# A change to a kernel

A Trainium2 kernel in raw Bass. Each change is traced through the code before it is run; then its result is given, and at the end why.

## The inputs

From the reference program:

~~~python
D_MODEL = 2048
BATCH = 1
SEQ = 256
DEPTH = 2
GRID_W = 64
CTX_LEN = 256
Q_BLOCK = 128
ROPE_THETA = 10000.0
EPS = 1e-6
ALPHA = (2 * DEPTH) ** 0.25
BETA = (8 * DEPTH) ** -0.25
N_EVEN = (DEPTH + 1) // 2
N_ODD = DEPTH // 2
CONV_WIDTH = D_MODEL // 2
CONV_SIZE = 3
MLA_HEADS = D_MODEL // 256
MLA_Q_RANK = 512
MLA_KV_RANK = 512
MLA_NOPE = 128
MLA_ROPE = 64
MLA_V = 128
MIX_EVEN = CONV_WIDTH + MLA_HEADS * MLA_V
EVEN_IN = 3 * CONV_WIDTH + MLA_Q_RANK + MLA_KV_RANK + MLA_ROPE + MIX_EVEN
GQA_HEAD_DIM = 128
GQA_HEADS = D_MODEL // GQA_HEAD_DIM
GQA_KV_HEADS = GQA_HEADS // 4
GQA_GROUP = GQA_HEADS // GQA_KV_HEADS
MIX_ODD = GQA_HEADS * GQA_HEAD_DIM
ODD_IN = MIX_ODD + 2 * GQA_KV_HEADS * GQA_HEAD_DIM + MIX_ODD
DEPTH_2 = 1
W_BRANCH = D_MODEL // 2
N_BRANCH = 3
NA_HEADS = 16
NA_HEAD_DIM = W_BRANCH // NA_HEADS
NA_WIN_H = 8
NA_WIN_W = 16
POOL_WINDOWS = (2, 4, 8, 16)
POOL_GROUPS = len(POOL_WINDOWS)
POOL_GROUP_DIM = W_BRANCH // POOL_GROUPS
RWKV_LORA = 64
def setup_inputs(seed=0):
    out = dict(first_inputs(seed))
    for name, value in second_inputs(seed + 1).items():
        if name != "x":
            out[name + "_2"] = value
    return out
def setup_inputs(seed=0):
    import zlib
    import numpy as np
    out = dict(_drawn_inputs(seed))
    spreads = {}
    factors = {'ctx': 8.0,
     'c_ctx': 4.717,
     'b_mod': 8.0,
     'a_q_norm': 8.0,
     'a_w_qb': 8.0,
     'a_kv_norm': 8.0,
     'a_w_kvb': 4.69,
     'c_w_in': 3.213,
     'c_q_norm': 8.0,
     'c_k_norm': 8.0,
     'c_w_out': 3.177,
     'norm_g_2': 3.87,
     'b_mod_2': 3.977,
     'na_rpb_2': 200.0,
     'pool_scale_2': 14.931,
     'rw_w2_2': 8.0,
     'rw_k_k_2': 128.843,
     'rw_k_a_2': 4.744,
     'rw_lnx_g_2': 64.0,
     'rw_lnx_b_2': 200.0}
    for name, (base, spread) in spreads.items():
        noise = np.random.default_rng([zlib.crc32(name.encode()), seed]).standard_normal(out[name].shape)
        drawn = base * np.exp(spread * noise) if base else spread * noise
        out[name] = jnp.asarray(drawn.astype(out[name].dtype))
    for name, factor in factors.items():
        out[name] = (out[name] * factor).astype(out[name].dtype)
    return out
~~~

## The kernel

This version passes the check below. Parts that the changes do not touch are left out, as marked.

~~~python
import math
from contextlib import ExitStack
import concourse.bass as bass
from concourse import mybir
F32 = mybir.dt.float32
ALU = mybir.AluOpType
ACT = mybir.ActivationFunctionType
AX = mybir.AxisListType.X
ds = bass.ds
P = 128
D = 2048
SEQ = 256
W = D // 2
KD = D // P
# ... lines 15 to 26 left out
HG = 4
# ... lines 28 to 31 left out
    for dst, src in pairs:
# ... lines 33 to 39 left out
class FirstMods:
    def __init__(self, nc, st, name, w, x_sources, vectors):
        self.nc, self.name = nc, name
        self.src = w.rearrange("(p k) n -> p k n", p=P)
# ... lines 44 to 49 left out
        self.bias = st.enter_context(nc.sbuf_tensor(f"{name}_bias", [P, 2 * KD], F32))
# ... lines 51 to 60 left out
        for n, src in enumerate(self.x_sources):
# ... lines 62 to 66 left out
    def run(self, ident, cond_tile, turned, cols, norm_cols, load_next, wait_zeros):
# ... lines 68 to 71 left out
        with ExitStack() as st:
# ... lines 73 to 76 left out
            rows_cleared, pick_ready, vec_turned, x_turned, read, copied, cols_turned, cols_ready = [
                nc.alloc_semaphore(f"{name}_{s}") for s in names]
# ... lines 79 to 121 left out
            def _(v):
# ... lines 123 to 132 left out
                for g in range(0, n_groups, 2):
                    v.wait_ge(x_turned, g + 1)
                    to, ps = x_group(g)
                    v.tensor_copy(to, ps).then_inc(x_evicted[0], 1)
                v.wait_ge(x_evicted[1], n_groups // 2)
                for c in range(self.n_chunks):
# ... lines 139 to 141 left out
                    for who in range(2):
                        last = v.tensor_tensor(cols[:, who * 48 + 4 * c:who * 48 + 4 * c + 4], col_ps[c % 2][:, who:8:2],
# ... lines 144 to 151 left out
            def _(act):
                for g in range(1, n_groups, 2):
                    act.wait_ge(x_turned, g + 1)
                    to, ps = x_group(g)
# ... lines 156 to 381 left out
def attention(nc, name, ident, loops, heads, q_tiles, parts, q_src, k_src, v_src, dv, out,
# ... lines 383 to 385 left out
    kv = 1 if shared_k else heads
# ... lines 387 to 395 left out
    with ExitStack() as st:
# ... lines 397 to 408 left out
        ps = [st.enter_context(nc.psum_tensor(f"{name}_ps{b}", [P, NCH], F32)) for b in range(8)]
# ... lines 410 to 587 left out
    def __init__(self, nc, st, name, cond, chunks, n_buffers, n_pieces, n_acc=2):
        self.cond, self.chunks, self.NB, self.NP, self.KP, self.NA = cond, chunks, n_buffers, n_pieces, KD // n_pieces, n_acc
# ... lines 590 to 631 left out
class ModRows:
    def __init__(self, nc, st, name, ident, jobs, n_cols_jobs, banks, turned_rows, part):
        self.ident, self.jobs, self.n_cols_jobs, self.banks, self.turned_rows = ident, jobs, n_cols_jobs, banks, turned_rows
# ... lines 635 to 639 left out
        self.made, self.summed, self.copied, self.rows_loaded, self.added, self.turned, self.taken = [
            nc.alloc_semaphore(f"{name}_{s}") for s in ("made", "summed", "copied", "rows_loaded", "added", "turned", "taken")]
# ... lines 642 to 650 left out
        src = self.jobs[j][0]
# ... lines 652 to 655 left out
        for n, (rows, biases, out, factor) in enumerate(self.turned_rows):
# ... lines 657 to 683 left out
    def take(self, v):
# ... lines 685 to 689 left out
        for n, (rows, biases, out, factor) in enumerate(self.turned_rows):
            v.wait_ge(self.turned, n + 1)
            src = self.banks[2 + n][:, 0:64].rearrange("p (c x) -> p c x", c=2)
            to = out.rearrange("p (c x) -> p c x", c=2)
# ... lines 694 to 711 left out
NH, HD = 16, 64
F_A, F_B, F_K, F_BH, F_KH, F_WC, F_V, F_R, F_AV = range(9)
# ... lines 714 to 755 left out
def mix_latents(nc, name, proj, I, rw, outlet):
    mixed, feat = rw["mixed"], rw["feat"]
# ... lines 758 to 795 left out
def mix_context(nc, name, proj, I, rw, last_job):
    mixed, feat = rw["mixed"], rw["feat"]
# ... lines 798 to 831 left out
PAIR_LOADS = ((0, 0), (0, 1), (1, 0), (1, 1), (1, 2), (1, 3), (0, 2), (0, 3))
class Store:
    def __init__(self, nc, st, jobs, n_slots):
        self.jobs, self.NS = jobs, n_slots
        self.pair = [isinstance(j[0], tuple) for j in jobs]
# ... lines 837 to 843 left out
        self.slot = [st.enter_context(nc.sbuf_tensor(f"store_w{s}", [P, KD // 4, NCH], F32)) for s in range(n_slots)]
        self.w_loaded = [nc.alloc_semaphore(f"store_w_loaded{s}") for s in range(n_slots)]
        self.quarter_read, self.tile_done, self.piece_read, self.piece_made = [
            nc.alloc_semaphore(f"store_{s}") for s in ("quarter_read", "tile_done", "piece_read", "piece_made")]
# ... lines 848 to 889 left out
    def load(self, sp, end):
        for i in range(self.issued, min(end, len(self.loads))):
            n, q = self.loads[i]
            if self.pair[n]:
                side, q = PAIR_LOADS[q]
# ... lines 895 to 907 left out
    def quarter(self, i):
        return self.slot[i % self.NS]
# ... lines 910 to 927 left out
class Ring:
# ... lines 929 to 932 left out
        self.pair = [isinstance(job[0], tuple) for job in jobs]
# ... lines 934 to 957 left out
        product, n, j = self.claims[m - self.NB]
        if product == "tile":
            wait_tile_taken(self.first[n] + j)
        elif product in (1, 5):
# ... lines 962 to 970 left out
    def units(self, pe, n):
# ... lines 972 to 974 left out
        for q in range(4):
            i = self.store.load_of[self.base + n] + q
            self.store.wait_quarter(pe, i)
            for j, tb in enumerate(tbs):
                out = self.out(self.first[n] + j)
                for k in range(kq):
                    lhs = act_tile(q * kq + k, tb)
                    if len(tbs) == 1:
                        to, first, last = self.thirds(out)[(q * kq + k) % 3], q * kq + k < 3, q * kq + k >= KT - 3
                    else:
                        to, first, last = out, q == 0 and k == 0, q == 3 and k == kq - 1
# ... lines 986 to 1006 left out
        for product in PAIR_ORDER:
# ... lines 1008 to 1089 left out
        before = sum(len(job[1]) * (job[0].shape[0] // P) for job in self.jobs[:n])
# ... lines 1091 to 1136 left out
        if self.made is not None and product in self.STEPS:
            pe.wait_ge(self.made, (self.STEPS.index(product) + 1) * len(self.low))
def project_pairs(nc, name, store, outlet, inputs, projections, side, n_banks=8):
# ... lines 1140 to 1200 left out
def project(nc, name, store, outlet, act_tile, projections, side, n_banks=8):
    with ExitStack() as st:
# ... lines 1203 to 1205 left out
        thirds = [[st.enter_context(nc.sbuf_tensor(f"{name}_third{n}{r}", [2, NCH], F32)) for r in range(3)]
# ... lines 1207 to 1245 left out
def out_norm_pairs(nc, name, store, outlet, ident, mixed, mixed_buffer, rows_t, turned_in, spare, w_out, x_src, x_dst, gate_rows, gate_bias,
                   gain, bias, scale, shift, projections, side, rms=False):
    with ExitStack() as st:
# ... lines 1249 to 1275 left out
        before = outlet.take(sum(n_out))
        tp = [st.enter_context(nc.psum_tensor(f"{name}_tp{b}", [P, NCH], F32)) for b in range(4)]
        (pe_done, dve_done, act_done, vec_loaded, gate_made, centred, squared, varied, rooted, turned) = [
            nc.alloc_semaphore(f"{name}_{s}") for s in (
# ... lines 1280 to 1334 left out
        def after(eng, who, *item):
            eng.wait_ge(sem_of[who], place[who, item])
# ... lines 1337 to 1399 left out
        def _(v):
# ... lines 1401 to 1415 left out
            def sum_(what, n):
# ... lines 1417 to 1428 left out
                x, tb, side = result(what, n)
# ... lines 1430 to 1434 left out
                v.scalar_tensor_tensor(zt(tb)[:, cols[c]], zt(tb)[:, cols[c]], ALPHA, y, ALU.mult, ALU.add,
                                       accum_out=stat[tb][:, c:c + 1]).then_inc(dve_done, 1)
# ... lines 1437 to 1450 left out
            def norm(tb):
# ... lines 1452 to 1464 left out
                v.scalar_tensor_tensor(zt(tb)[:, :], zt(tb)[:, :], s[:, 13:14], affine[:, 1, :], ALU.mult,
                                       ALU.add).then_inc(dve_done, 1)
            def rms_(tb):
# ... lines 1468 to 1477 left out
                v.tensor_scalar(turn_source(tb)[:, :], zt(tb)[:, :], s[:, 21:22], None, ALU.mult).then_inc(dve_done, 1)
            def mixed_(tb):
# ... lines 1480 to 1482 left out
                last.then_inc(dve_done, 1)
            def turn(tb):
# ... lines 1485 to 1489 left out
                last.then_inc(dve_done, 1)
# ... lines 1491 to 1517 left out
        def _(act):
# ... lines 1519 to 1546 left out
            def mixed_(tb):
# ... lines 1548 to 1550 left out
                last.then_inc(act_done, 1)
            def turn(tb):
# ... lines 1553 to 1559 left out
                last.then_inc(act_done, 1)
# ... lines 1561 to 1566 left out
            def copy(t):
# ... lines 1568 to 1572 left out
                act.activation(stage[i % 4][:, :w.shape[1]], g.out(t), ACT.Copy).then_inc(act_done, 1)
                after(act, "act", "copy", t)
                outlet.store(act, i, dst(tbs[j]), w.shape[1])
            def store_result(what, n):
                if n < NO:
                    return
                x, tb, side = result(what, n)
# ... lines 1580 to 1618 left out
def features_and_project(nc, name, store, outlet, ident, proj, I, C, rw, act_tile, projections, mix, pool_w, pool_scale, pooled_to):
    feat, bonus = rw["feat"], rw["bonus"]
    G, GD, HALF = 4, W // 4, W // 2
    with ExitStack() as st:
# ... lines 1623 to 1636 left out
        ps = [st.enter_context(nc.psum_tensor(f"{name}_ps{b}", [P, HALF], F32)) for b in range(4)]
# ... lines 1638 to 1640 left out
        (lora_w_loaded, vec_loaded, sums_loaded, lora_turned, lora_ready, pre_done, pre_biased, gates_ready, sums_done, exps_ready,
         feats_done, pool_loaded, scale_loaded, pooled, diffed, mapped, scaled, pool_stored, copied) = [
            nc.alloc_semaphore(f"{name}_{s}") for s in (
# ... lines 1644 to 1651 left out
        chunks = (slice(0, HD), slice(HD, P))
# ... lines 1653 to 1693 left out
        def _(pe):
            def lora_(n):
                pe.wait_ge(lora_loaded[n % 2], 16 * (n // 2 + 1))
                pe.transpose(ps[2][:, 0:P], lora[n % 2][:, :], ident).then_inc(lora_turned, 1)
# ... lines 1698 to 1734 left out
            def products():
# ... lines 1736 to 1740 left out
            run = {"lora": lora_, "pre": pre, "sums": sums_, "pool": pool_, "map": map_}
# ... lines 1742 to 1813 left out
        def _(act):
# ... lines 1815 to 1843 left out
            def pool_(a):
                act.wait_ge(pooled, a + 1)
                act.activation(diff[:, :, :], pp[:, :, :], ACT.Copy).then_inc(diffed, 1)
# ... lines 1847 to 1855 left out
            run = {"lora": lora_, "pre": pre, "sums": sums_, "pool": pool_, "copy": copy}
# ... lines 1857 to 1860 left out
        def _(pool):
# ... lines 1862 to 1889 left out
            def store(i):
# ... lines 1891 to 1893 left out
                pool.dma_start(feat[d, 0:6, rows, cs].rearrange("f t c -> t f c"), outs[d][:, 0:6, :]).then_inc(stored[d], 16)
                if n < 2:
                    pool.dma_start(feat[d, F_R, rows, cs], outs[d][:, 6, :]).then_inc(stored[d], 16)
# ... lines 1897 to 1925 left out
def latents_and_project(nc, name, store, outlet, ident, sources, scale, projections, side, sources_of):
    WL, KL = 512, 4
    with ExitStack() as st:
        def sb(n, shape):
            return st.enter_context(nc.sbuf_tensor(f"{name}_{n}", shape, F32))
        turned = sb("turned", [P, 8 * WL])
# ... lines 1932 to 1956 left out
        def _(pe):
# ... lines 1958 to 1964 left out
            def products():
# ... lines 1966 to 2027 left out
def attend_and_project(nc, name, store, outlet, ident, plan, scale, dv, act_tile, projections, lead, last_source, first=None,
                       mod_jobs=None, rows_t=None, conv_src=None, inputs=None):
    with ExitStack() as st:
# ... lines 2031 to 2045 left out
        (filled, turn_copied, scored, maxed, exped, p_copied, summed, scaled, zeroed, masked, mask_loaded, copied, gated,
         conv_loaded) = [
            nc.alloc_semaphore(f"{name}_{s}") for s in (
# ... lines 2049 to 2052 left out
        rows = ModRows(nc, st, f"{name}_rows", ident, *mod_jobs[0:2], sc + tp, mod_jobs[2],
                       [rows_t[:, 2 * s:2 * s + 2, W:D] for s in range(2)]) if mod_jobs else None
# ... lines 2055 to 2172 left out
        def _(pe):
# ... lines 2174 to 2212 left out
            def products():
# ... lines 2214 to 2342 left out
        def _(act):
# ... lines 2344 to 2348 left out
            def prob_(u):
                m = use_of["prob", u]
                act.wait_ge(filled, m + 1)
                act.activation(prob_t[u % 2][:, :units[u].n], tp[m % 2][:, :units[u].n], ACT.Copy).then_inc(p_copied, 1)
# ... lines 2353 to 2376 left out
            def result(what, n):
                w, tbs, func, dst = projections[n]
                x, tb, side = result_of[what]
# ... lines 2380 to 2407 left out
        def _(pool):
# ... lines 2409 to 2415 left out
            def mask(n):
# ... lines 2417 to 2421 left out
                for a in plan.biases(n):
                    last = pool.tensor_tensor(a, a, plan.mask, ALU.add)
# ... lines 2424 to 2551 left out
class Stream:
    def __init__(self, nc, st, name, store, outlet, act_tile, projections):
# ... lines 2554 to 2558 left out
        self.ps = [st.enter_context(nc.psum_tensor(f"{name}_ps{r}", [P, NCH], F32)) for r in range(2)]
# ... lines 2560 to 2591 left out
    def sum_halves(self, v, t):
# ... lines 2593 to 2596 left out
        v.tensor_tensor(self.stage(t), self.stage(t), self.ps[1][:, :], ALU.add).then_inc(self.summed, 1)
    def evict(self, act, t):
# ... lines 2599 to 2601 left out
        act.activation(self.stage(t), self.stage(t), func or ACT.Copy).then_inc(self.evicted, 1)
        act.wait_ge(self.evicted, t + 1)
        self.outlet.store(act, self.out_of + t, dst(tbs[j]))
def rwkv_scan(nc, name, store, outlet, ident, C, rw, act_tile, projections, yo, y_stored):
    feat, scan = rw["feat"], rw["scan"]
    GW = HG * HD
    with ExitStack() as st:
# ... lines 2609 to 2612 left out
        raw = [sb(f"raw{s}_", [P, 9, GW]) for s in range(2)]
        ft = sb("ft", [P, 8, P])
        at, akt, rbt, rkt = [sb(n, [P, HG, HD]) for n in ("at", "akt", "rbt", "rkt")]
        lt = sb("lt", [P, N_LEVELS, HG, HD])
        tm, tmt, y1 = sb("tm", [P, HG, HD]), sb("tmt", [P, HG, HD]), sb("y1", [P, HG, HD])
        tz = sb("tz", [P, HG, P])
        pm, m0, q = sb("pm", [P, HG, HD]), sb("m0", [P, HG, HD]), sb("q", [P, HG, HD])
        dg, m = sb("dg", [P, HG, HD]), sb("m", [P, HG, HD])
        first = [tmt[0], q[1]]
        ps = [st.enter_context(nc.psum_tensor(f"{name}_ps{d}", [P, 3, NCH], F32)) for d in range(2)]
        tables = nc.alloc_semaphore(f"{name}_tables")
        raw_loaded = [[nc.alloc_semaphore(f"{name}_raw_loaded{d}{s}") for s in range(2)] for d in range(2)]
        pe_done, dve_done, act_done, pool_done = [
            [nc.alloc_semaphore(f"{name}_{s}{d}") for d in range(2)] for s in ("pe_done", "dve_done", "act_done", "pool_done")]
        gemm_side = Stream(nc, st, f"{name}_g", store, outlet, act_tile, projections)
        block = st.enter_context(nc.Block(no_gpsimd_drain=True))
        groups = NH // HG
        steps = [([2, 3, 0, 1][s], [3, 2, 1, 0][s], s >= 2) for s in range(4)]
        rounds = [(g, s) for g in range(groups) for s in range(4)]
        levels = range(1, N_LEVELS + 1)
        def stages(eng, lat):
            return {
# ... lines 2635 to 2641 stand in the diff
        sem_of = {"pe": pe_done, "dve": dve_done, "act": act_done, "pool": pool_done}
        total = {e: sum(len(stages(e, s[2])) for s in steps) for e in sem_of}
        def after(eng, d, who, g, s, stage):
            n = sum(len(stages(who, x[2])) for x in steps[:s]) + stages(who, steps[s][2]).index(stage) + 1
            eng.wait_ge(sem_of[who][d], g * total[who] + n)
# ... lines 2647 to 2649 left out
        share = {"products": 10, "av": 1, "turned": 3, "tz": 3, "half": 5, "level": 5}
# ... lines 2651 to 2657 left out
        def mask(d, i):
            return masks[:, d, i, :].unsqueeze(1).broadcast_to([P, HG, HD])
        def quarter(d, b, o):
            return ps[d][:, b, o * GW:(o + 1) * GW].rearrange("p (h c) -> p h c", c=HD)
        chunks = [slice(0, HD), slice(HD, P)]
        def turned_chunk(d, c):
# ... lines 2664 to 2671 stand in the diff
            return masks[:, d, i, :].unsqueeze(1).unsqueeze(1).broadcast_to([P, 2, HG // 2, HD])
# ... lines 2673 to 2682 stand in the diff
                sp.dma_start(masks[c, :, :, :], C["masks"][:, :, c, c].rearrange("d i s t -> s d i t")).then_inc(tables, 16)
                sp.dma_start(eye2[c, :], C["ident"][c, c]).then_inc(tables, 16)
            def load(n, piece):
                g, s = rounds[n]
                tf, tr, lat = steps[s]
                fs = slice(2 * piece, min(2 * piece + 2, 8 if lat else 7))
                for d in range(2):
                    if n >= 2 and piece == 0:
# ... lines 2691 to 2696 stand in the diff
            for n in range(2):
                for piece in range(N_PIECES):
                    load(n, piece)
            gemm_side.load_after(sp, 0)
            for n in range(2, len(rounds)):
                for piece, stage in enumerate(PACE):
                    g, s = rounds[n - 1]
# ... lines 2704 to 2709 left out
        def _(pe):
# ... lines 2711 to 2713 left out
            def turned(d, g, s, lat):
                loaded(pe, d, g, s)
                if (g, s) != (0, 0):
                    g0, s0 = rounds[4 * g + s - 1]
                    after(pe, d, "dve", g0, s0, "m2")
                    after(pe, d, "act", g0, s0, "y" if steps[s0][2] else "outer")
                for j, f in enumerate((F_A, F_B, F_K, F_R)[:4 if lat else 3]):
                    for p in range(2):
                        mm = pe.transpose(turned_tiles(d, j // 2)[:, 2 * (j % 2) + p, :],
                                          raw[s % 2][d][:, f, p * P:(p + 1) * P], ident)
                mm.then_inc(pe_done[d], 1)
            def inner(d, o, x, y):
                for hp in range(0, HG, 2):
                    for h, to in ((hp, 0), (hp + 1, 1), (hp, 1), (hp + 1, 0)):
# ... lines 2728 to 2735 stand in the diff
                inner(d, AT, 1, 0)
                mm = inner(d, AK, 2, 0)
                if lat:
                    inner(d, RK, 2, 3)
                    mm = inner(d, RB, 1, 3)
                mm.then_inc(pe_done[d], 1)
            def av_(d, g, s, lat):
                after(pe, d, "dve", g, s, "ak")
                for h in range(HG):
                    for c in chunks:
                        mm = pe.matmul(quarter(d, 1, 0)[c, h, :], akt[d][c, h, :],
                                       raw[s % 2][d][c, F_V, h * HD:(h + 1) * HD], start=True, stop=True)
                mm.then_inc(pe_done[d], 1)
            def half(k):
                def f(d, g, s, lat):
# ... lines 2751 to 2756 left out
                    mm.then_inc(pe_done[d], 1)
                return f
            def level(k):
                def f(d, g, s, lat):
                    after(pe, d, "dve", g, s, f"y{k}")
                    after(pe, d, "act", g, s, f"tt{k - 1}")
                    for h in range(HG):
                        for c in range(2):
                            at_ = turned_chunk(d, c)
                            mm = pe.matmul(quarter(d, 0, 0)[chunks[c], h, :], y1[d][at_, h, :], tmt[d][at_, h, :], start=True, stop=True)
                    mm.then_inc(pe_done[d], 1)
                return f
            def tz_(d, g, s, lat):
                after(pe, d, "act", g, s, f"tt{N_LEVELS}")
                for h in range(HG):
                    for c in chunks:
                        x = raw[s % 2][d][c, F_A:F_AV + 1:F_AV - F_A, h * HD:(h + 1) * HD]
                        mm = pe.matmul(turned_tiles(d, 0)[c, h, :], tmt[d][c, h, :], x, start=True, stop=True)
                mm.then_inc(pe_done[d], 1)
            def outer(d, g, s, lat):
                after(pe, d, "act", g, s, "tz")
# ... lines 2778 to 2822 stand in the diff
                run[f"half{k}"], run[f"level{k}"] = half(k), level(k)
            unit = gemm_side.units(pe)
            for _n in range(units_by(0)):
                next(unit)
            for i, (g, s, stage, d) in enumerate(visits):
                run[stage](d, g, s, steps[s][2])
# ... lines 2829 to 2831 left out
        def _(v):
            v.wait_ge(tables, 64)
            eye = eye2[:, :].unsqueeze(1).broadcast_to([P, HG, HD])
            def ft_(d, g, s, lat):
                after(v, d, "pe", g, s, "turned")
                v.tensor_copy(ft[d][:, 0:4, :], turned_tiles(d, 0)).then_inc(dve_done[d], 1)
            def at_(d, g, s, lat):
# ... lines 2839 to 2843 left out
                v.sem_inc(dve_done[d], 1)
            def t0(d, g, s, lat):
                after(v, d, "pool", g, s, "eye")
                v.transpose(tm[d][:, :, :], first[d][:, :, :]).then_inc(dve_done[d], 1)
            def ak(d, g, s, lat):
                v.tensor_tensor(by_parity(akt[d]), product(d, AK), mask_by_parity(d, STRICT), ALU.mult).then_inc(dve_done[d], 1)
            def y_(k):
                def f(d, g, s, lat):
                    after(v, d, "pe", g, s, f"half{k}")
                    v.tensor_tensor(y1[d][:, :, :], quarter(d, 2, 0), eye, ALU.add).then_inc(dve_done[d], 1)
                return f
            def t_(k):
                def f(d, g, s, lat):
                    after(v, d, "pe", g, s, f"level{k}")
                    v.transpose(tm[d][:, :, :], quarter(d, 0, 0)).then_inc(dve_done[d], 1)
                return f
# ... lines 2860 to 2880 stand in the diff
                if s == 0:
                    v.drain()
                    for d in range(2):
                        v.memset(m[d][:, :, :], 0.0)
                    v.drain()
                names = stages("dve", steps[s][2])
                order = [("ft", 0), ("ft", 1), ("at", 0), ("at", 1), ("ak", 0), ("t0", 0), ("ak", 1), ("t0", 1)]
                order += [(stage, d) for stage in names[4:] for d in range(2)]
                for stage, d in order:
                    while t < tiles_by(visit_of[(g, s, made_by.get(stage, stage), d)]):
# ... lines 2891 to 2896 left out
        def _(act):
            def copies(name_of_product, pairs, turned_first=None):
                def f(d, g, s, lat):
                    if name_of_product:
                        after(act, d, "pe", g, s, name_of_product)
                    if turned_first:
                        after(act, d, "dve", g, s, turned_first)
                    for dst, src in pairs(d, lat, raw[s % 2][d]):
                        act.activation(dst, src, ACT.Copy)
                    act.drain()
                    act.sem_inc(act_done[d], 1)
                return f
# ... lines 2909 to 2924 stand in the diff
                    return [(tmt[d][:, :, :], src)]
                return [(tmt[d][chunks[1 - c], :, :], src[chunks[c]]) for c in range(2)]
            run["tt0"] = copies(None, lambda d, lat, x: swapped(d, first[d][:, :, :]) if d == 1 else [], "t0")
            for k in levels[:-1]:
                run[f"tt{k}"] = copies(f"level{k}", lambda d, lat, x: swapped(d, quarter(d, 0, 0)), f"t{k}")
            run[f"tt{N_LEVELS}"] = copies(f"level{N_LEVELS}", lambda d, lat, x: [(tmt[d][:, :, :], quarter(d, 0, 0))])
            t = 0
            for g, s in rounds:
                for stage in stages("act", steps[s][2]):
                    for d in range(2):
                        while t < tiles_by(max(0, visit_of[(g, s, {"ft": "turned", "rb_rk": "products", "tt0": "products"}.get(stage, stage.replace("tt", "level")), d)] - 6)):
# ... lines 2936 to 2941 left out
        def _(pool):
            pool.wait_ge(tables, 64)
            eye = eye2[:, :].unsqueeze(1).broadcast_to([P, HG, HD])
            for g, s in rounds:
                tf, tr, lat = steps[s]
                for d in range(2):
                    after(pool, d, "dve", g, s, "at")
                    pool.tensor_tensor(first[d][:, :, :], first[d][:, :, :], eye, ALU.add).then_inc(pool_done[d], 1)
                    pool.tensor_tensor(lt[d][:, 0, :, :], at[d][:, :, :], mask(d, FIRST + 1), ALU.mult).then_inc(pool_done[d], 1)
                for k in levels[1:]:
                    for d in range(2):
                        pool.tensor_tensor(lt[d][:, k - 1, :, :], at[d][:, :, :], mask(d, FIRST + k),
                                           ALU.mult).then_inc(pool_done[d], 1)
                if lat:
                    for t in (rbt, rkt):
# ... lines 2957 to 2959 left out
                for d in range(2):
                    loaded(pool, d, g, s)
                    pool.tensor_tensor(dg[d][:, :, :], raw[s % 2][d][:, F_WC, :].rearrange("p (h c) -> p h c", h=HG),
                                       eye, ALU.mult).then_inc(pool_done[d], 1)
# ... lines 2964 to 2975 stand in the diff
        def sb(n, shape):
            return st.enter_context(nc.sbuf_tensor(f"{name}_{n}", shape, F32))
        branch_t = sb("branch_t", [P, 24 * SEQ])
        merged_t, merged_sums = h_buffer[:, 0:KD * SEQ], h_buffer[:, KD * SEQ:2 * KD * SEQ]
        def branch_tile(b):
            return lambda k, tb: branch_t[:, (8 * b + k) * SEQ + tb * P:(8 * b + k) * SEQ + (tb + 1) * P]
        cols = [slice(c * NCH, (c + 1) * NCH) for c in range(4)]
# ... lines 2983 to 3018 left out
        own = [(2, 0), (2, 1)]
# ... lines 3020 to 3024 left out
        def pair_job(n, what, ahead=None, **extra):
# ... lines 3026 to 3067 left out
        sem_of = {"pe": pe_done, "dve": dve_done, "act": act_done}
        def after(eng, who, *item):
            eng.wait_ge(sem_of[who], place[who, item])
# ... lines 3071 to 3083 left out
        def _(pe):
# ... lines 3085 to 3094 left out
            def turn(item):
# ... lines 3096 to 3107 left out
                mm.then_inc(pe_done, 1)
# ... lines 3109 to 3121 left out
        def _(v):
            def mix(b, tb):
                v.wait_ge(mix_loaded[tb], 32 * (b + 1) if b < 2 else 64 + 32)
                val, gt = mixes[:, tb, 0, :], mixes[:, tb, 1, :]
                if b < 2:
                    v.tensor_tensor(val, val, gt, ALU.mult).then_inc(dve_done, 1)
# ... lines 3128 to 3146 left out
                v.tensor_scalar(s[:, 2, :], s[:, 0, :], 1.0 / HD, LNX_EPS, ALU.mult, ALU.add).then_inc(varied, 1)
# ... lines 3148 to 3158 left out
                v.tensor_tensor(val, yt, gt, ALU.mult).then_inc(dve_done, 1)
            def turn(item):
                v.wait_ge(pe_done, place["pe", item])
                src = bank_of(item)[:, :].rearrange("p (k t) -> p k t", t=P)
                v.tensor_copy(turned_to(item), src).then_inc(dve_done, 1)
            def add(t):
# ... lines 3165 to 3175 left out
                if b == 0:
                    v.tensor_tensor(m, g.out(t), lg, ALU.mult).then_inc(dve_done, 1)
# ... lines 3178 to 3180 left out
                v.tensor_tensor(m, m, gated[tb][:, :], ALU.add).then_inc(dve_done, 1)
            def gates():
# ... lines 3183 to 3185 left out
                v.sem_inc(dve_done, 1)
# ... lines 3187 to 3201 left out
            def sum_(what, n):
                add_up(what, n)
                slot, tb, side = result_of[what]
# ... lines 3205 to 3208 left out
                v.tensor_tensor(x[tb][:, cols[c]], x[tb][:, cols[c]], y, ALU.add).then_inc(dve_done, 1)
# ... lines 3210 to 3215 left out
            def final(tb):
# ... lines 3217 to 3224 left out
                v.scalar_tensor_tensor(x[tb], x[tb], s[:, 7:8], gain, ALU.mult, ALU.mult).then_inc(dve_done, 1)
# ... lines 3226 to 3248 left out
        def _(act):
            def squares(what, n):
                slot, tb, side = result_of[what]
# ... lines 3252 to 3261 left out
            for item in order:
                if item[0] == "logit":
                    what, n = item[1:]
                    slot, tb, side = result_of[what]
                    g.wait_added(act, n, what, 0)
                    act.activation(logit_own[side][:, tb, :], stage[slot][:, :], ACT.Sigmoid).then_inc(act_done, 1)
                elif item[0] == "snap":
                    snap(*item[1:])
                elif item[0] == "turn" and taker[item] == "act":
                    act.wait_ge(pe_done, place["pe", item])
# ... lines 3272 to 3274 left out
                    act.activation(turned_to(item), src, ACT.Copy).then_inc(act_done, 1)
# ... lines 3276 to 3287 left out
        def _(pool):
            pool.memset(half[:, :], 0.5).then_inc(half_made, 1)
            pool.wait_ge(half_made, 1)
            def load_mix(b):
                for tb in LAT:
                    if b:
                        after(pool, "dve", "mix", b - 1, tb)
                        pool.wait_ge(pe_done, place["pe", ("turn", "b", b - 1, tb, 1)])
# ... lines 3296 to 3305 left out
                if i >= 4:
                    after(pool, "dve", "add", g.first[1 + 4 * from_dram[i - 4][0] + from_dram[i - 4][1]] + 1)
                pool.dma_start(logit[i % 4][:, :, :], logit_src(b, c)).then_inc(logit_loaded[i % 4], 16)
            def load_readout(tb):
                if tb:
# ... lines 3311 to 3317 stand in the diff
                pool.wait_ge(varied, tb + 1)
                pool.tensor_tensor(stat[tb][:, 3, :], stat[tb][:, 2, :], half[:, :], ALU.pow).then_inc(powered, 1)
            load_mix(0)
            for i in range(4):
                load_logit(i)
# ... lines 3323 to 3334 left out
            pool.wait_ge(pe_done, place["pe", ("turn", "b", 2, 1, 1)])
# ... lines 3336 to 3342 left out
def build(nc, I, C, result, kind="Internal", upto=99):
# ... lines 3344 to 3369 left out
    with ExitStack() as st:
        ident_t = st.enter_context(nc.sbuf_tensor("ident", [P, P], F32))
        turned = st.enter_context(nc.sbuf_tensor("turned", [P, KD * 4 * P], F32))
        cond = st.enter_context(nc.sbuf_tensor("cond", [P, 2, KD, 2], F32))
        cols = [st.enter_context(nc.sbuf_tensor(f"cols{l}", [P, 96], F32)) for l in range(3)]
        norm_cols = st.enter_context(nc.sbuf_tensor("norm_cols", [P, 24], F32))
        ident = ident_t[:, :]
# ... lines 3377 to 3425 left out
        yo = [st.enter_context(nc.sbuf_tensor(f"scan_yo{d}", [P, HG, HD], F32)) for d in range(2)]
        y_stored = [nc.alloc_semaphore(f"scan_y_stored{d}") for d in range(2)]
# ... lines 3428 to 3440 left out
        with ExitStack() as s2:
            raw = s2.enter_context(nc.sbuf_tensor("cond_raw", [P, 2, 2, KD], F32))
# ... lines 3443 to 3617 left out
    before, upto = i[:, None] < i[None, :], i[:, None] <= i[None, :]
# ... lines 3619 to 3631 left out
def kernel(**inputs):
# ... lines 3633 to 3650 left out
    result = nc.dram_tensor("out_0", (1, SEQ, D), F32, kind="ExternalOutput").ap()
# ... lines 3652 to 3654 left out
~~~

## The check

Each version is built for the chip and then run in the instruction-level simulator with its race detector on. The run must end, and the outputs must be finite and agree with the reference within bounds. A version can fail by a data race, a semaphore race, a deadlock, NaN or inf, wrong values, a read of memory that it has not written, or a refusal by the build. The simulator fills memory that was never written with NaN and refuses most reads of bytes that still belong to an earlier tile.

## Change 1, to the kernel above

~~~diff
--- before.py
+++ after.py
@@ -2635,7 +2635,7 @@
                 "pe": ["turned", "products", "half1", "level1", "av"] + [f"{a}{k}" for k in levels[1:] for a in ("half", "level")]
                 + ["tz", "outer", "chain1"] + ["y"] * lat + ["chain2"],
                 "dve": ["ft", "at", "ak", "t0"] + [f"{a}{k}" for k in levels for a in ("y", "t")][:-1]
-                + ["pm", "m1", "m2"],
+                + ["pm", "m1"] + ["q", "yo"] * lat + ["m2"],
                 "act": ["ft"] + ["rb_rk"] * lat + ["tt0", "tt1", "av"] + [f"tt{k}" for k in levels[1:]] + ["tz", "outer"] + ["y"] * lat,
                 "pool": ["eye"] + [f"lt{k}" for k in levels] + ["rb", "rk"] * lat + ["dg"],
             }[eng]
@@ -2664,8 +2664,10 @@
             return chunks[c ^ d]
         def product(d, o):
             return ps[d][:, 0:2, o * P:(o + 1) * P].rearrange("p e (a c) -> p e a c", c=HD)
-        def crossed(d, b, o):
-            return ps[d][:, b:b + 2, o * P:(o + 1) * P].rearrange("p e (a c) -> p e a c", c=HD)
+        def by_chunk(t):
+            return t.rearrange("p (c a) k -> p c a k", c=2)
+        def pair(d, b, o):
+            return ps[d][:, b, o * P:(o + 1) * P].rearrange("p (a k) -> p a k", k=HD)
         def by_parity(t):
             return t.rearrange("p (a e) c -> p e a c", e=2)
         def mask_by_parity(d, i):
@@ -2673,10 +2675,11 @@
         def turned_tiles(d, b):
             return ps[d][:, b, :].rearrange("p (j c) -> p j c", c=P)
         STRICT, UPTO, FIRST = 0, 1, 2
-        PACE, N_PIECES = ("products", "level1", "level3", "level5"), 4
+        PACE, N_PIECES, N_LOADS = ("products", "level1", "level3", "level5"), 4, 8
+        PM, RBZ, M0 = range(3)
         AT, RK, AK, RB = range(4)
         def loaded(eng, d, g, s):
-            eng.wait_ge(raw_loaded[d][s % 2], 16 * N_PIECES * (2 * g + s // 2 + 1))
+            eng.wait_ge(raw_loaded[d][s % 2], 16 * N_LOADS * (2 * g + s // 2 + 1))
         @block.sync
         def _(sp):
             for c in chunks:
@@ -2691,6 +2694,12 @@
                         after(sp, d, "pe", *rounds[n - 2], "chain2")
                         after(sp, d, "pool", *rounds[n - 2], "dg")
                     r = (tf, tr)[d] * P
+                    if fs.stop == F_WC + 1:
+                        decay = feat[d, F_WC, r:r + P, g * GW:(g + 1) * GW].rearrange("(c t) (a e k) -> c e t a k", c=2, e=2, k=HD)
+                        for c, e in ((0, 0), (1, 1), (0, 1), (1, 0)):
+                            sp.dma_start(raw[s % 2][d][chunks[e], F_WC, c * P:(c + 1) * P].rearrange("p (a k) -> p a k", k=HD), decay[c, e]
+                                         ).then_inc(raw_loaded[d][s % 2], 16)
+                        fs = slice(fs.start, F_WC)
                     sp.dma_start(raw[s % 2][d][:, fs, :],
                                  feat[d, fs, r:r + P, g * GW:(g + 1) * GW].rearrange("f t c -> t f c")
                                  ).then_inc(raw_loaded[d][s % 2], 16)
@@ -2728,8 +2737,6 @@
                         mm = pe.matmul(product(d, o)[chunks[to], h % 2, h // 2, :], head(ft[d], h, x)[:, chunks[to]],
                                        head(ft[d], h, y)[:, chunks[to]], start=True, stop=True)
                 return mm
-            by_quadrant = [(h, c, where) for hp in range(0, HG, 2)
-                           for h, c, where in ((hp, 0, 0), (hp, 1, 1), (hp + 1, 1, 0), (hp + 1, 0, 1))]
             def products(d, g, s, lat):
                 after(pe, d, "dve", g, s, "ft")
                 after(pe, d, "act", g, s, "ft")
@@ -2778,45 +2785,54 @@
                 if lat:
                     after(pe, d, "pool", g, s, "rb")
                 x = raw[s % 2][d]
-                for h in range(HG):
-                    ch = slice(h * HD, (h + 1) * HD)
-                    for a in chunks:
-                        pe.matmul(quarter(d, 0, 0)[a, h, :], tz[d][a, h, :HD], x[a, F_BH, ch], start=True, stop=True)
-                    for a, b in (chunks, chunks[::-1]):
-                        pe.matmul(quarter(d, 2, 0)[b, h, :], x[a, F_BH, ch], tz[d][a, h, HD:], start=True, stop=False)
-                    if lat:
-                        for a in chunks:
-                            pe.matmul(quarter(d, 1, 1)[a, h, :], tz[d][a, h, :HD], rbt[d][a, h, :], start=True, stop=False)
-                    for a, b in (chunks, chunks[::-1]):
-                        mm = pe.matmul(quarter(d, 2, 0)[b, h, :], x[a, F_KH, ch], x[a, F_V, ch], start=False, stop=True)
-                    if lat:
-                        for a in chunks:
-                            mm = pe.matmul(quarter(d, 1, 1)[a, h, :], x[a, F_R, ch], ident[a, a], start=False, stop=True)
+                for a in range(HG // 2):
+                    for what in ("p", "rb", "bz", "kv") if lat else ("p", "bz", "kv"):
+                        for c, e in ((0, 0), (1, 1), (0, 1), (1, 0)):
+                            h, rows, to = 2 * a + e, chunks[c], chunks[e]
+                            ch = slice(h * HD, (h + 1) * HD)
+                            if what == "p":
+                                pe.matmul(product(d, PM)[to, c, a, :], tz[d][rows, h, :HD], x[rows, F_BH, ch], start=True, stop=True)
+                            elif what == "rb":
+                                pe.matmul(product(d, RBZ)[to, c, a, :], tz[d][rows, h, :HD], rbt[d][rows, h, :], start=True, stop=True)
+                            elif what == "bz":
+                                pe.matmul(product(d, M0)[to, c, a, :], x[rows, F_BH, ch], tz[d][rows, h, HD:], start=True, stop=False)
+                            else:
+                                mm = pe.matmul(product(d, M0)[to, c, a, :], x[rows, F_KH, ch], x[rows, F_V, ch], start=False, stop=True)
                 mm.then_inc(pe_done[d], 1)
             def chain(i):
                 def f(d, g, s, lat):
                     after(pe, d, "dve", g, s, "pm" if i == 0 else "m1")
                     c = (d + i) % 2
-                    a, b = slice(64 * c, 64 * c + 64), slice(64 * (1 - c), 64 * (1 - c) + 64)
-                    for h in range(HG):
-                        mm = pe.matmul(turned_tiles(d, 0)[b, h, i * HD:(i + 1) * HD], pm[d][a, h, :], m[d][a, h, :],
-                                       start=True, stop=True)
+                    for a in range(HG // 2):
+                        for e in chunks:
+                            mm = pe.matmul(pair(d, 2, 2 + i)[e, a, :], by_chunk(pm[d])[e, c, a, :], by_chunk(m[d])[e, c, a, :],
+                                           start=True, stop=True)
                     mm.then_inc(pe_done[d], 1)
                 return f
             def y(d, g, s, lat):
                 after(pe, d, "dve", g, s, "m1")
+                after(pe, d, "dve", g, s, "q")
                 after(pe, d, "act", g, s, "outer")
                 after(pe, d, "pool", g, s, "rk")
-                x = raw[s % 2][d]
-                for hp in range(0, HG, 2):
-                    for n in range(3):
-                        for h, c, where in by_quadrant[2 * hp:2 * hp + 4]:
-                            a, ch = chunks[c], slice(h * HD, (h + 1) * HD)
-                            lhs, rhs = ((rbt[d][a, h, :], tz[d][a, h, HD:]), (rkt[d][a, h, :], x[a, F_V, ch]),
-                                        (q[d][a, h, :], m[d][a, h, :]))[n]
-                            mm = pe.matmul(crossed(d, 1, 2)[chunks[where], h % 2, h // 2, :], lhs, rhs,
-                                           start=(n == 0), stop=(n == 2))
-                mm.then_inc(pe_done[d], 1)
+                if d == 0:
+                    return
+                for a in range(HG // 2):
+                    for n in range(4):
+                        for b, e in ((0, 0), (0, 1), (1, 0), (1, 1)):
+                            x, h, rows, to = raw[s % 2][b], 2 * a + e, chunks[e], chunks[e ^ b]
+                            own, c = n < 3, e if n < 3 else 1 - e
+                            ch = slice(h * HD, (h + 1) * HD)
+                            lhs, rhs = ((rbt[b][rows, h, :], tz[b][rows, h, HD:]), (rkt[b][rows, h, :], x[rows, F_V, ch]),
+                                        (by_chunk(q[b])[rows, c, a, :], by_chunk(m[b])[rows, c, a, :]))[min(n, 2)]
+                            pe.matmul(pair(b, 0, 0 if own else 1)[to, a, :], lhs, rhs, start=(n in (0, 3)), stop=(n in (2, 3)))
+                    for n in range(2):
+                        for b, e in ((0, 0), (0, 1), (1, 0), (1, 1)):
+                            x, h, rows, to = raw[s % 2][b], 2 * a + e, chunks[1 - e], chunks[e ^ b]
+                            ch = slice(h * HD, (h + 1) * HD)
+                            lhs, rhs = ((rbt[b][rows, h, :], tz[b][rows, h, HD:]), (rkt[b][rows, h, :], x[rows, F_V, ch]))[n]
+                            mm = pe.matmul(pair(b, 1, 0)[to, a, :], lhs, rhs, start=(n == 0), stop=(n == 1))
+                            if (a, n, e) == (1, 1, 1):
+                                mm.then_inc(pe_done[b], 1)
             run = {"turned": turned, "products": products, "av": av_, "tz": tz_, "outer": outer,
                    "chain1": chain(0), "chain2": chain(1), "y": y}
             for k in levels:
@@ -2860,21 +2876,26 @@
             def pm_(d, g, s, lat):
                 after(v, d, "pe", g, s, "outer")
                 after(v, d, "pool", g, s, "dg")
-                v.tensor_tensor(pm[d][:, :, :], quarter(d, 0, 0), dg[d][:, :, :], ALU.add).then_inc(dve_done[d], 1)
+                v.tensor_tensor(by_chunk(pm[d]), product(d, PM), by_chunk(dg[d]), ALU.add).then_inc(dve_done[d], 1)
+            def q_(d, g, s, lat):
+                v.tensor_tensor(by_chunk(q[d]), product(d, RBZ), ft[d][:, 6:8, :].rearrange("p a (c k) -> p c a k", c=2),
+                                ALU.add).then_inc(dve_done[d], 1)
+            def yo_(d, g, s, lat):
+                after(v, d, "act", g, s, "y")
+                v.tensor_tensor(yo[d][:, 2:4, :], yo[d][:, 2:4, :], pair(d, 1, 0), ALU.add).then_inc(dve_done[d], 1)
             def m_(i):
                 def f(d, g, s, lat):
                     after(v, d, "pe", g, s, f"chain{i + 1}")
                     if i == 0:
                         after(v, d, "act", g, s, "outer")
                     c = (d + i) % 2
-                    b = slice(64 * (1 - c), 64 * (1 - c) + 64)
-                    v.tensor_tensor(m[d][b, :, :], turned_tiles(d, 0)[b, :, i * HD:(i + 1) * HD], m0[d][b, :, :],
+                    v.tensor_tensor(by_chunk(m[d])[:, 1 - c, :, :], pair(d, 2, 2 + i), by_chunk(m0[d])[:, c, :, :],
                                     ALU.add).then_inc(dve_done[d], 1)
                 return f
-            run = {"ft": ft_, "at": at_, "ak": ak, "t0": t0, "pm": pm_, "m1": m_(0), "m2": m_(1)}
+            run = {"ft": ft_, "at": at_, "ak": ak, "t0": t0, "pm": pm_, "m1": m_(0), "m2": m_(1), "q": q_, "yo": yo_}
             for k in levels:
                 run[f"y{k}"], run[f"t{k}"] = y_(k), t_(k)
-            made_by = {"ft": "turned", "at": "products", "ak": "products", "t0": "products", "pm": "outer", "m1": "chain1", "m2": "chain2"}
+            made_by = {"ft": "turned", "at": "products", "ak": "products", "t0": "products", "pm": "outer", "q": "chain1", "yo": "y", "m1": "chain1", "m2": "chain2"}
             made_by.update({f"{a}{k}": f"{b}{k}" for k in levels for a, b in (("y", "half"), ("t", "level"))})
             t = 0
             for g, s in rounds:
@@ -2909,16 +2930,15 @@
             def y(d, g, s, lat):
                 after(act, d, "pe", g, s, "y")
                 if g > 0 or s > 2:
-                    act.wait_ge(y_stored[d], 48 * (2 * g + s - 2))
-                act.activation(by_parity(yo[d]), crossed(d, 1, 2), ACT.Copy).then_inc(act_done[d], 1)
+                    act.wait_ge(y_stored[d], 64 * (2 * g + s - 2))
+                act.activation(yo[d][:, :, :], quarter(d, 0, 0), ACT.Copy).then_inc(act_done[d], 1)
             run = {
                 "ft": copies("turned", lambda d, lat, x: [(ft[d][:, 4:8 if lat else 6, :],
                                                         turned_tiles(d, 1)[:, 0:4 if lat else 2, :])]),
                 "av": copies("av", lambda d, lat, x: [(x[:, F_AV, :].rearrange("p (h c) -> p h c", h=HG), quarter(d, 1, 0))]),
                 "rb_rk": copies("products", lambda d, lat, x: [(by_parity(rbt[d]), product(d, RB)), (by_parity(rkt[d]), product(d, RK))], "ak"),
                 "tz": copies("tz", lambda d, lat, x: [(tz[d][:, :, :], turned_tiles(d, 0))]),
-                "outer": copies("outer", lambda d, lat, x: [(m0[d][:, :, :], quarter(d, 2, 0))]
-                                + ([(q[d][:, :, :], quarter(d, 1, 1))] if lat else [])),
+                "outer": copies("outer", lambda d, lat, x: [(by_chunk(m0[d]), product(d, M0))]),
                 "y": y}
             def swapped(d, src):
                 if d == 0:
@@ -2964,12 +2984,12 @@
                 if lat:
                     for d in range(2):
                         r = (tf, tr)[d] * P
-                        after(pool, d, "act", g, s, "y")
-                        to = scan[d, r:r + P, g * GW:(g + 1) * GW].rearrange("t (a e c) -> t e a c", e=2, c=HD)
-                        src = by_parity(yo[d])
-                        pool.dma_start(to[:, 0, :, :], src[:, 0, :, :]).then_inc(y_stored[d], 16)
-                        for c in range(2):
-                            pool.dma_start(to[chunks[c], 1, :, :], src[chunks[1 - c], 1, :, :]).then_inc(y_stored[d], 16)
+                        after(pool, d, "dve", g, s, "yo")
+                        to = scan[d, r:r + P, g * GW:(g + 1) * GW].rearrange("(c t) (a e k) -> c e t a k", c=2, e=2, k=HD)
+                        for side in range(2):
+                            e = side ^ d
+                            for other in range(2):
+                                pool.dma_start(to[e ^ other, e], yo[d][chunks[side], 2 * other:2 * other + 2, :]).then_inc(y_stored[d], 16)
 def merge_and_out(nc, name, store, outlet, y_stored, ident, h_inputs, h_buffer, mix_src, gate_src, scan_src, bonus_src, logit_src, w_merge, w_branch,
                   w_out, x_src, gate_row, gate_bias, final_gain, lnx_gain, lnx_bias, result):
     with ExitStack() as st:
@@ -3311,7 +3331,7 @@
                     after(pool, "dve", "mix", 2, 0)
                 else:
                     for d in range(2):
-                        pool.wait_ge(y_stored[d], 48 * 2 * NH // HG)
+                        pool.wait_ge(y_stored[d], 64 * 2 * NH // HG)
                 pool.dma_start(pad[:, 2, :], scan_src(1, tb)).then_inc(y2_loaded, 16)
                 pool.dma_start(pad[:, 3, :], bonus_src(tb)).then_inc(bonus_loaded, 16)
             def power(tb):
~~~

### Trace

1. The diff, hunk by hunk.
 - DVE stages gain "q" and "yo" (latent rounds) between "m1" and "m2".
 - Views: `by_chunk` and `pair` replace `crossed`.
 - `N_LOADS` = 8 and slots `PM, RBZ, M0` = 0, 1, 2 are added. The `loaded` count changes, and raw's F_WC loads in four DMAs.
 - `by_quadrant` is removed; PE `outer`, `chain` and `y` are rewritten over ps[d] banks 0, 1 and 2.
 - DVE `pm_` and `m_` are re-indexed; `q_` and `yo_` are new.
 - ACT `y` copies `quarter(d, 0, 0)`, and ACT `outer` copies only m0.
 - Pool stores become four DMAs per direction, and `y_stored` goes from 48 to 64, in `merge_and_out` too.

2. Load counts. Pieces cover 0:2, 2:4, 4:6 and 6:8 (6:7 without lat). F_WC is 5, so only piece 2 has `fs.stop == F_WC + 1`. It issues four decay DMAs plus field 4. That gives 3 + 4 + 1 = 8 DMAs, or 128 increments, equal to `16 * N_LOADS`. The decay lands at partition half e, columns (c, a, k). All four (c, e) pairs are written, so the F_WC row is fully covered. Pool's `dg` views it as h = 2c + a, which is `by_chunk`. This closes.

3. Store counts. Each latent round stores four DMAs per d, 64 increments. At g=0, s=3 ACT waits for 64*1; the last total is 64*2*16//4 = 512, equal to 4 groups * 2 rounds * 64. Own values sit at side e^d for token chunk e, and `to[e ^ other, e]` with `chunks[side]` matches. Pool waits for "yo" before storing, and ACT waits for the stores before reusing yo. This closes.

4. Layout in `outer`. `product(d, PM)[to, c, a, :]` puts token chunk c in bank c and head parity e in partition half e, from row tile c. Row tile 0 therefore writes bank 0 and row tile 1 bank 1, so two row tiles do not meet in one bank. For M0, "bz" starts in (bank c, half e) and the next write in that bank and half is "kv" with start=False. No other start falls between them, so the partial sum survives. a=1 starts a fresh group later. Bank 0 was freed by ACT "tz", which `outer` awaits; bank 1's "av" copy precedes "tz" on ACT. This closes.

5. Recurrence. d=0, i=0: c=0, chain1 uses pm and m at c=0 and m1 writes m[:,1] from `pair(d,2,2)` plus m0[:,0]. For i=1, c=1, m2 writes m[:,0] from `pair(d,2,3)`. d=1 mirrors this. Row tile e writes half e of bank 2: two row tiles share a bank but not a quadrant, and the Trainium skill's PSUM page reports the collision per bank × quadrant. Each DVE add has one PSUM input. This closes.

6. q. RBZ gives [channel, token] and `ft[d][:, 6:8, :]` is R transposed: tiles for j=3 are bank 1, tiles 2 and 3. The sum equals the removed `x[a, F_R, ch]` by `ident` product. ft was written by ACT "ft", an earlier count than the "outer" that m1 awaited on the DVE queue. The next "turned" waits for m2, after q, so ft is intact. `first[1]` is q[1], but its ACT reader tt0 precedes ACT "outer", which m1 also awaited. This closes.

7. y. For n = 0..2 the own term goes to `pair(b,0,0)`, for n = 3 to `pair(b,0,1)`, and the other-chunk terms go to `pair(b,1,0)`. In bank 0 row tile e always writes half e^b; in bank 1 row tile 1-e writes half e^b. Each quadrant sees one row tile. The n=3 start comes after the first group has ended. ACT copies bank 0 columns 0–255 to yo, and `yo_` adds bank 1 columns 0–127 to `yo[:, 2:4]`: head 2a+e, chunk 1-e in both. The reused PM and RBZ columns, and the M0 columns in the same banks, are guarded by the waits for DVE "q" and ACT "outer" in both calls of `y`.

8. Is there a cycle? DVE issues pm, m1, q, yo, m2 with both directions per stage. q needs only `outer`; PE y needs q; ACT y needs PE y; yo needs ACT y; m2 needs chain2. No edge returns. The construction of `visits` is left out; `if d == 0: return` with increments on `pe_done[b]` needs both y visits before either chain2. The stage-major orders on ACT and DVE agree with that, but this part stays unseen.

9. Readers of banks after `outer`. Old code: DVE pm read `quarter(d, 0, 0)` in bank 0, while ACT read bank 2 and bank 1 through `quarter(d, 1, 1)`. New code: `pm_` reads `product(d, PM)`, banks 0 and 1, columns 0–127, all partitions. ACT "outer" reads `product(d, M0)`, the same banks 0 and 1, columns 256–383, all partitions. What orders them? `pm_` waits for PE "outer" and pool "dg". ACT waits through `copies("outer", ...)` with no `turned_first` argument, so only for PE "outer". m1's wait for ACT "outer" is after pm, so it does not separate the two. dg depends only on the loads and earlier Pool work, so it can be done long before. Both reads can thus be released by the same PE increment.

10. Does a read against a read count? The Trainium skill's PSUM page says that ScalarE and VectorE reads of one bank and quadrant at the same time raise the collision error, disjoint columns included. The neighbouring code orders exactly such pairs: "rb_rk" passes "ak" although it takes nothing from akt, and `tt{k}` passes `t{k}` before reading the same `quarter(d, 0, 0)`. "ft" splits DVE and ACT over banks 0 and 1. The new pm/outer pair has neither a split nor a wait.

11. Remaining pairs. q follows m1, which waits for ACT "outer". ACT y reads bank 0 while nothing on DVE reads it; yo waits for ACT y; m2 and chain2 use bank 2. PE y's writes wait for all readers of banks 0 and 1. Only the pm/outer pair is loose.

12. Weighing. Counts, layouts, accumulation and recurrence hold as far as printed. The certain structural gap is the unordered ACT and DVE access to banks 0 and 1 of ps[d] after `outer`, possible from the first round. Values would be unaffected unless the conflict is flagged, so the doubt is whether the detector treats two reads as a conflict. The forecast is a PSUM bank conflict between DVE `pm_` and ACT "outer".

Verdict before the run: it fails with a data race (chance of passing: 36 in 100).

### Result

The version deadlocked.

~~~text
DeadlockException: Deadlock detected!
simulate(): machine quiescent with 33 timeline(s) still parked — deadlock:
  core 0 I-15972: parked on SemWait { wait: SyncWait { sync_type: semaphore, id: 146, ant_name: Some("scan_pe_done0"), wait_mode: sem_ge_imm, wait_value: Some(19), wait_reg: None }, receive_overhead_ns: 0 }
  core 0 I-16465: parked on SemWait { wait: SyncWait { sync_type: semaphore, id: 144, ant_name: Some("scan_raw_loaded10"), wait_mode: sem_ge_imm, wait_value: Some(128), wait_reg: None }, receive_overhead_ns: 29 }
  core 0 I-24094: parked on SemWait { wait: SyncWait { sync_type: semaphore, id: 147, ant_name: Some("scan_pe_done1"), wait_mode: sem_ge_imm, wait_value: Some(1), wait_reg: None }, receive_overhead_ns: 7 }
[cut]
~~~

## Trying a fix

The cut message shows `scan_raw_loaded10` awaited at 128, which is `16 * N_LOADS` for direction 1, slot 0, in the first round. `scan_pe_done1` at 1 awaits that direction's first "turned"; `scan_pe_done0` at 19 is likely a later wait behind the same stall. In `load`, `fs` is set once, before `for d in range(2)`. At piece 2, direction 0 meets `fs.stop == F_WC + 1`, issues four decay DMAs and rebinds `fs` to `slice(4, 5)`. Direction 1 then sees a stop of 5, skips its decay loads and issues only field 4. It gets four DMAs, 64 increments, instead of eight. The added line `fs = slice(fs.start, F_WC)` set this off; step 2 counted only one direction. A repair must give each direction the full range. Lowering the count would leave direction 1's F_WC unloaded, so the slice is built inside the loop.

~~~diff
--- before.py
+++ after.py
@@ -2689,6 +2689,6 @@
                 g, s = rounds[n]
                 tf, tr, lat = steps[s]
-                fs = slice(2 * piece, min(2 * piece + 2, 8 if lat else 7))
                 for d in range(2):
+                    fs = slice(2 * piece, min(2 * piece + 2, 8 if lat else 7))
                     if n >= 2 and piece == 0:
                         after(sp, d, "pe", *rounds[n - 2], "chain2")
~~~

Each direction now starts piece 2 with `slice(4, 6)`, so both issue 3 + 4 + 1 = 8 loads and reach 128 in the first round, with F_WC filled. No new semaphore or buffer appears. The risk is what the early deadlock hid: the new outer, chain and y layouts have not run, and `pm_` and ACT "outer" still read banks 0 and 1 without order, which the check may or may not flag. The traced layouts favour a pass. Chance of passing: 70 in 100.

The patched version failed with a data race.

~~~text
PsumBankConflict: PSUM bank conflict (core 0): DVE READ(scan_ps0) and the earlier Activation READ(scan_ps0) both use PSUM bank 0, partitions 0-31, and nothing orders them: the earlier instruction is Activation instruction #1046 and engine DVE is only synchronized with Activation instructions through #1044. Two engines may not access one 2048-byte PSUM bank within the same 32-partition quadrant at the same time, reads included and whether or not their bytes overlap (here partitions 0-127 on Activation and 0-127 on DVE): the bank is one single-ported RAM per partition and the hardware does not arbitrate. On trn2 the NEFF runs to completion and NRT reports TRAINIUM_NC_ERROR_TYPE_PSUM_COLLISION (NRT_EXEC_COMPLETED_WITH_ERR, code 1004), a colliding read can return corrupted data and a colliding Activation or DVE write is mostly dropped; measured for every pairing of a PE write, an Activation read or write and a DVE read or write in one block, clean across quadrants and across banks. Order the two with a semaphore wait, or put them on different banks. (neuron-cc's scheduler fences such pai
~~~

### A second try, on top of the first

The first fault is gone, and a second that the deadlock hid now shows. The message sets a DVE read of `scan_ps0` against the earlier Activation read #1046 in bank 0, partitions 0-31, with DVE synchronized with Activation only through #1044. This fits step 9's pair. `pm_` reads `product(d, PM)`, banks 0 and 1, columns 0-127; ACT "outer" reads `product(d, M0)`, the same banks, columns 256-383. Both wait for PE "outer", but neither waits for the other; `m1` waits for ACT "outer" only after `pm_`. Moving M0 out of its old bank 2 set this off. A repair can put the two reads on different banks or order them. Passing "pm" as `turned_first` does so as "rb_rk" does with "ak", and leaves `m1`, `q` and PE `y` their waits for ACT "outer".

~~~diff
--- before.py
+++ after.py
@@ -2939,5 +2939,5 @@
                 "rb_rk": copies("products", lambda d, lat, x: [(by_parity(rbt[d]), product(d, RB)), (by_parity(rkt[d]), product(d, RK))], "ak"),
                 "tz": copies("tz", lambda d, lat, x: [(tz[d][:, :, :], turned_tiles(d, 0))]),
-                "outer": copies("outer", lambda d, lat, x: [(by_chunk(m0[d]), product(d, M0))]),
+                "outer": copies("outer", lambda d, lat, x: [(by_chunk(m0[d]), product(d, M0))], "pm"),
                 "y": y}
             def swapped(d, src):
~~~

ACT "outer" now reads banks 0 and 1 only after `pm_` has finished in that direction. `pm_` needs PE "outer" and Pool "dg", neither of which is seen to need ACT "outer" of that round, so no cycle appears. "pm" stands in the DVE stages of every round. The remaining risks are the left-out waits around the interleaved projection tiles and the values of the new layouts, which no run has yet compared. A pass is likely. Chance of passing: 83 in 100.

The patched version passed the check.

The run confirms that the patched version builds, ends without a race report and agrees with the reference; it was not run on a chip. The patch cures both faults. Its price is that ACT "outer", and what follows it on the ACT queue, now waits for `pm_`. The second hunk was never run without the first. The second try gives `q` its own wait for ACT "outer", but `q_` has no `after` line and relies on `m1` ahead of it. The first try's reading of 19 was a guess, since `N_LEVELS` is left out.

## Why change 1 failed

Two rules decide the case. First, `loaded` holds both directions to one count, so each trip of `for d in range(2)` has to issue all the DMAs counted. Before the change the body only read `fs`: one DMA per piece went to each direction, matching `16 * N_PIECES`. A chip would hang too, since the missing increments are never issued (not run).

Second, two engines may not use one PSUM bank and quadrant at the same time, reads and disjoint columns included, as the Trainium skill's PSUM page says. The PE increment that releases two readers does not order them. Before the change these lines were kept apart by their banks: `pm_` read `quarter(d, 0, 0)` in bank 0, and ACT "outer" read bank 2 and, in latent rounds, bank 1. On a chip this pair could return wrong data where the two reads overlap (not run).

The trace in hindsight. Step 2 went wrong. It counted "3 + 4 + 1 = 8 DMAs" for one direction and applied the total to both, without running d=1 after `fs = slice(fs.start, F_WC)`. "The F_WC row is fully covered" is therefore false for direction 1, as is step 12's claim that the counts hold.

Steps 9 and 10 rightly found the second fault. The first run deadlocked instead, the second reported that pair, and the patched version orders it with `"pm"`. The verdict's data race was thus real but not the first fault to show. Step 12 said that values would be unaffected unless the conflict is flagged. That is false: colliding readers can get wrong data whether or not a check flags them (not run on a chip).

To carry over. When a change rebinds a variable inside a loop but the variable is set outside it, run the second trip by hand. Count each semaphore's increments separately for each direction before comparing them with the wait.
